# A change to a kernel

A Trainium2 kernel in raw Bass. Each change is traced through the code before it is run; then its result is given, and at the end why.

## The inputs

From the reference program:

~~~python
D_MODEL = 1024
BATCH = 1
SEQ = 512
DEPTH = 1
CHUNK = 64
QBLK = 128
ATT_HEADS = 16
ATT_HEAD_DIM = 64
ATT_WIDTH = ATT_HEADS * ATT_HEAD_DIM
POOL_WINDOWS = (2, 4, 8, 16)
POOL_GROUPS = len(POOL_WINDOWS)
POOL_WIDTH = D_MODEL
POOL_GROUP_DIM = POOL_WIDTH // POOL_GROUPS
SSM_EXPAND = 2
SSM_INNER = SSM_EXPAND * D_MODEL
SSM_HEAD_DIM = 64
SSM_HEADS = SSM_INNER // SSM_HEAD_DIM
SSM_GROUPS = 4
SSM_HEADS_PER_GROUP = SSM_HEADS // SSM_GROUPS
SSM_STATE = 128
SSM_CONV = 4
SSM_CONV_DIM = SSM_INNER + 2 * SSM_GROUPS * SSM_STATE
N_BRANCHES = 3
N_EXPERTS = 16
N_EXPERT_GROUPS = 4
EXPERTS_PER_GROUP = N_EXPERTS // N_EXPERT_GROUPS
TOP_K = 2
EXPERT_DFF = 512
MOE_BLOCK = 256
DEEPNORM_ALPHA = (2 * DEPTH) ** 0.25
DEEPNORM_BETA = (8 * DEPTH) ** -0.25
LN_EPS = 1e-5
RMS_EPS = 1e-6
IN_SPLITS = (ATT_WIDTH, ATT_WIDTH, ATT_WIDTH, ATT_HEADS, POOL_WIDTH,
             SSM_INNER, SSM_CONV_DIM, SSM_HEADS, N_BRANCHES * D_MODEL)
IN_WIDTH = sum(IN_SPLITS)
DEPTH_2 = 2
def setup_inputs(seed=0):
    out = dict(first_inputs(seed))
    for name, value in second_inputs(seed + 1).items():
        if name != "x":
            out[name + "_2"] = value
    return out
def setup_inputs(seed=0):
    import zlib
    import numpy as np
    out = dict(_drawn_inputs(seed))
    spreads = {}
    factors = {'b_forget': 44.68,
     'pool_scale': 3.384,
     'conv_b': 8.0,
     'd_skip': 6.687,
     'ssm_norm_w': 3.836,
     'b_ada': 2.943,
     'ln_ffn_b': 2.697,
     'mla_q_norm_2': 8.0,
     'mla_kv_norm_2': 8.0,
     'ssm_log_dt_2': 61.976,
     'ssm_a_re_2': 64.0,
     'ssm_a_im_2': 55.736,
     'ssm_b_re_2': 64.0,
     'ssm_b_im_2': 64.0,
     'ssm_c_re_2': 64.0,
     'ssm_c_im_2': 64.0,
     'ssm_b_glu_2': 64.0,
     'mlp_b1_2': 8.0,
     'mlp_b2_2': 6.092,
     'mod_mix_b_2': 8.0,
     'mod_ffn_b_2': 5.072,
     'ln_mix_b_2': 3.735,
     'ln_ffn_b_2': 3.889}
    for name, (base, spread) in spreads.items():
        noise = np.random.default_rng([zlib.crc32(name.encode()), seed]).standard_normal(out[name].shape)
        drawn = base * np.exp(spread * noise) if base else spread * noise
        out[name] = __import__('jax').numpy.asarray(drawn.astype(out[name].dtype))
    for name, factor in factors.items():
        out[name] = (out[name] * factor).astype(out[name].dtype)
    return out
~~~

## The kernel

This version passes the check below. Parts that the changes do not touch are left out, as marked.

~~~python
from contextlib import ExitStack, contextmanager
import math
import concourse.bass as bass
from concourse import mybir
F32 = mybir.dt.float32
I32 = mybir.dt.int32
F32R = mybir.dt.float32r
ALU = mybir.AluOpType
ACT = mybir.ActivationFunctionType
AX = mybir.AxisListType
P = 128
D = 1024
KD = D // P
T = 512
TB = T // P
STRIP = 512
FT = STRIP // P
HALF = STRIP // 2
HT = HALF // P
HEADS, HD = 16, 64
G_SSM, R_SSM, P_SSM, N_SSM = 4, 8, 64, 128
# ... lines 22 to 39 left out
KE = DFF // P
# ... lines 41 to 45 left out
MLA_HEADS, NOPE, ROPE, VD = 8, 128, 64, 128
QL, KVL = 256, 128
GC, STATE = 16, 64
# ... lines 49 to 79 left out
class Steps:
    def __init__(self, eng, sem, base=0):
        self.eng, self.sem, self.base, self.n = eng, sem, base, 0
# ... lines 83 to 92 left out
class Kernel:
    def __init__(self, nc, stack, ins):
        self.nc, self.stack, self.ins = nc, stack, ins
        self.finished = []
        self.qkv_loaded = [stack.enter_context(nc.semaphore(f"qkv_loaded{slot}")) for slot in range(2)]
        self.raw_loaded = [stack.enter_context(nc.semaphore(f"raw_loaded{slot}")) for slot in range(4)]
        self.raw_base = [0] * 4
        self.ssm_loaded = [stack.enter_context(nc.semaphore(f"ssm_loaded{slot}")) for slot in range(4)]
        self.x_kept_loaded = stack.enter_context(nc.semaphore("x_kept_loaded"))
        self.rows_zeroed = stack.enter_context(nc.semaphore("rows_zeroed"))
        self.x_stored = stack.enter_context(nc.semaphore("x_stored"))
        self.x_back = stack.enter_context(nc.semaphore("x_back"))
        self.c_loaded = stack.enter_context(nc.semaphore("s5_c_loaded"))
        self.small_loaded = stack.enter_context(nc.semaphore("small_loaded"))
        self.ps = stack.enter_context(nc.psum_tensor("banks", [P, 8, 512], F32))
    def sb(self, name, shape, dt=F32, stack=None):
        row = 4 * math.prod(shape[1:])
        return (stack or self.stack).enter_context(self.nc.sbuf_tensor(name, shape, dt, align_bytes=ALIGN if row >= ALIGN else 32))
    @contextmanager
    def stage(self, name, *sems, primed=()):
        with ExitStack() as stack:
            s = {x: stack.enter_context(self.nc.semaphore(f"{name}_{x}")) for x in sems}
            self.primed = [(s[x], primed.count(x)) for x in dict.fromkeys(primed)]
            with self.nc.Block() as block:
                yield block, s, lambda n, shape, dt=F32: self.sb(f"{name}_{n}", shape, dt, stack)
            self.finished = list(s.values())
# ... lines 119 to 126 left out
def constant_tiles(k):
# ... lines 128 to 144 left out
    k.forget_store = k.nc.dram_tensor("forget_store", (HEADS, T), F32, kind="Internal").ap()
    k.col = lambda name, j=0: k.cols[:, places[name][0] + j:places[name][0] + j + 1]
DT_ROW = 32
GATED = DT_ROW + G_SSM * R_SSM
FIRST_ROWS = ("c", "b_ada", "pool_scale", "conv_b", "ssm_norm_w", "ln_mix_g", "ln_mix_b")
def opening_stage(k, plain, xt, xn, qkv):
    ps, places, w_in, w_ada = k.ps, k.places, k.ins["w_in"][0], k.ins["w_ada"][0]
# ... lines 152 to 158 stand in the diff
                 "root_done", "scaled", "n_turned", "n_copied", "exp_done", "silu_step", "silu_done", *(f"strip{n}" for n in range(2 * STRIPS)),
                 "vec_step", "silu_spread", "strips_done", "strips_copied", "strips_turned", "mod_step", "forget_loaded", "w_high", "w_low", "h_act", "h_dve",
                 "h_high", "h_low", "products_done") as (block, s, sb):
        rows = sb("rows", [P, groups, P])
        sig = sb("sig", [P, 2, KD])
        silu_wide, strip_rows = sb("silu_wide", [P, KD, GROUP]), sb("strip_rows", [P, STRIP])
        sq, q = sb("sq", [P, D]), sb("q", [P, QS, T])
        total, mean, var, rstd = (sb(n, [P, TB]) for n in ("total", "mean", "var", "rstd"))
        last_half = sb("last_half", [P, HK, STRIP])
        f_raw, f_parts = sb("f_raw", [P, KD, GATED]), sb("f_parts", [P, 2, KD, GATED], F32R)
        spare = plain.rearrange("p v k t -> p (v k t)")
        size = HK * STRIP
        def half_strip(n):
            if n < 3:
                return k.mod_w[n]
            if n < 7:
                return spare[:, (n - 3) * size:(n - 2) * size].rearrange("p (k n) -> p k n", k=HK)
            return last_half[:]
# ... lines 177 to 187 left out
                eng.dma_start(dst, a).then_inc(sem, 16)
        later_rows = [name for name in places if name not in FIRST_ROWS]
        @block.sync
        def _(sp):
            k.clear(sp)
            for b in range(TB):
# ... lines 194 to 202 stand in the diff
        @block.gpsimd
        def _(pool):
            pool.memset(rows[:], 0.0).then_inc(s["rows_zeroed"], 1)
            pool.memset(k.ident[:], 0.0).then_inc(s["pool_step"], 1)
            pool.memset(k.ones[:], 1.0).then_inc(s["pool_step"], 1)
            pool.memset(k.future_mask[:], 0.0).then_inc(s["pool_step"], 1)
# ... lines 209 to 219 left out
        def _(pe):
# ... lines 221 to 229 left out
                    pe.wait_ge(s["n_copied"], c - 3)
                for b in range(TB):
                    pe.wait_ge(s["scaled"], b + 1)
                    mm = pe.transpose(ps[:, c % 4, b * P:(b + 1) * P], xt[:, b, c * P:(c + 1) * P], k.ident[:])
                mm.then_inc(s["n_turned"], 1)
            def strips(half):
# ... lines 236 to 243 stand in the diff
                    mm.then_inc(s["strips_done"], 1)
            def turn_strips():
                pe.wait_ge(s["strips_copied"], 1)
                for f in range(FT):
                    mm = pe.transpose(ps[:, 6, f * P:(f + 1) * P], strip_rows[:, f * P:(f + 1) * P], k.ident[:])
                mm.then_inc(s["strips_turned"], 1)
# ... lines 250 to 282 left out
        def _(act):
# ... lines 284 to 294 left out
            act.dma_start(f_raw[:, :, 0:DT_ROW], columns(w_in, F0, DT_ROW)).then_inc(s["forget_loaded"], 16)
            act.dma_start(f_raw[:, :, DT_ROW:], columns(w_in, DT0, GATED - DT_ROW)).then_inc(s["forget_loaded"], 16)
# ... lines 297 to 395 left out
def load_qkv(k, sp, i):
    for j, first in enumerate((Q0, K0, V0)):
        sp.dma_start(k.qkv_raw[:, i % 2, j], columns(k.ins["w_in"][0], first + i * P, P)).then_inc(k.qkv_loaded[i % 2], 16)
def strip(k, slot, kt=KD):
    return k.w[:, slot, :].rearrange("p (k n) -> p k n", k=kt)
def columns(w, first, n=STRIP):
    return w[:, bass.ds(first, n)].rearrange("(k p) n -> p k n", p=P)
class Halves:
    def __init__(self, k, stack):
        self.k = k
        self.raw_loaded = [stack.enter_context(k.nc.semaphore(f"half_loaded{slot}")) for slot in range(4)]
        self.high_done, self.low_done, self.half_used = (stack.enter_context(k.nc.semaphore(f"half_{x}")) for x in ("high", "low", "used"))
        w_in, o = k.ins["w_in"][0], D // HALF
        gate = lambda branch: [columns(w_in, GATE0 + branch * D + n * HALF, HALF) for n in range(o)]
        rows = lambda w, first: [columns(w[first:first + D, :], n * HALF, HALF) for n in range(o)]
        self.sources, self.first = [], {}
        for name, group in (("merge_att", gate(0)), (None, rows(k.ins["w_attn_o"][0], 0)), ("pool", rows(w_in[:, U0:U0 + D], 0)), (None, gate(1)),
                            ("merge_ssm", gate(2)), (None, rows(k.ins["w_ssm_o"][0], 0)), (None, rows(k.ins["w_ssm_o"][0], D)),
                            ("mix_out", rows(k.ins["w_out"][0], 0))):
            if name:
                self.first[name] = len(self.sources)
            self.sources += group
# ... lines 418 to 422 left out
    def load(self, sp, n):
        if n >= 4:
            sp.wait_ge(self.low_done, n - 3)
        sp.dma_start(raw_half(self.k, n), self.sources[n]).then_inc(self.raw_loaded[n % 4], 16)
# ... lines 427 to 436 left out
        for kk in range(KD):
# ... lines 438 to 454 left out
class SplitProducts:
    SEMS = ("raw_loaded0", "raw_loaded1", "raw_loaded2", "raw_loaded3", "high_done", "low_done", "half_used", "x_high", "x_low")
    PRIMED = ("low_done", "half_used")
    def __init__(self, k, s, sb, parts=None):
        self.k, self.s = k, s
        self.parts = sb("w_parts", [P, 2, 2, KD, HALF], F32R) if parts is None else parts
# ... lines 461 to 463 left out
    def load(self, sp, n, src, base=0):
        if n >= 4:
            sp.wait_ge(self.s["low_done"], 1 + base + n - 3)
        elif not isinstance(base, int):
            sp.wait_ge(self.s["low_done"], 1 + base)
        sp.dma_start(self.raw(n), src).then_inc(self.s[f"raw_loaded{n % 4}"], 16)
# ... lines 470 to 493 left out
class SplitLinear(SplitProducts):
    HALVES = D // HALF
    def __init__(self, k, block, s, sb, w, x=None, then=None, x_parts=None, ahead=None, parts=None):
# ... lines 497 to 517 left out
        for kk in range(KD):
# ... lines 519 to 528 left out
        for kk in range(KD):
# ... lines 530 to 618 left out
def attention_stage(k, o, scratch, parts, halves, spare):
# ... lines 620 to 622 left out
    MOD_SLOTS, MOD_HALVES = 3, 6
    MOD_STRIPS, MOD_KD = MOD_HALVES // 2, KD // 2
    MOD_TILES = MOD_STRIPS * FT
    GROUP = 32
    mod_matrices = (k.ins["mod_mix_w_2"], k.ins["mod_ffn_w_2"])
    with k.stage("attention", "bias_loaded", "forget_step", "forget_act", "w_high", "w_low", "proj_done", "proj_copied", "v_turned", "v_copied",
# ... lines 629 to 647 left out
        def _(sp):
            k.clear(sp)
            def load_mod(m):
                i, j = m // MOD_HALVES, m % MOD_HALVES
                st, half = (j, 0) if i == final else (j // 2, j % 2)
                if m >= MOD_SLOTS:
                    sp.wait_ge(s["mod_used"], m - MOD_SLOTS + 1)
                sp.dma_start(mod_w[m % MOD_SLOTS], half_strip(i, st, half)).then_inc(s[f"mod_loaded{m % MOD_SLOTS}"], 16)
            def half_strip(i, st, half):
                layer, strip_no = i // (pairs // 2), i % (pairs // 2) * MOD_STRIPS + st
                rows = slice(half * MOD_KD * P, (half + 1) * MOD_KD * P)
                w = mod_matrices[strip_no // (3 * D // STRIP)][layer][rows, :]
                return columns(w, strip_no % (3 * D // STRIP) * STRIP)
            def load_forget(i):
                src = k.forget_store[2 * i:2 * i + 2, :].rearrange("(o h) t -> o h t", o=1).to_broadcast([P, 2, T])
                sp.dma_start(f_rows[:, i % 2], src).then_inc(s[f"f_loaded{i % 2}"], 16)
# ... lines 664 to 675 left out
            for i in range(pairs):
                for j in range(MOD_HALVES):
# ... lines 678 to 686 left out
                    if i == final - 1 and j >= MOD_SLOTS:
                        st = j - MOD_SLOTS
                        sp.dma_start(late[st], half_strip(final, st, 1)).then_inc(s[f"late_loaded{st}"], 16)
# ... lines 690 to 698 left out
        def _(pe):
            def project(i, j, first, last):
                bank = (4, 5, 7)[j] if i == 0 else 7
                if first == 0:
                    pe.wait_ge(s["w_low"], 3 * i + j + 1)
                    if i > 0 and j == 0:
                        pe.wait_ge(s["v_copied"], i)
# ... lines 706 to 742 left out
            def weigh(i, b):
                if b == 0:
                    pe.wait_ge(s["v_copied"], i + 1)
# ... lines 746 to 761 left out
            def sum_late(half, mine):
                for kk in mine:
                    for st in range(MOD_STRIPS):
                        if kk == 0 and half == 1:
                            pe.wait_ge(s[f"late_loaded{st}"], 16)
                        elif kk == 0:
                            pe.wait_ge(s[f"mod_loaded{st}"], 16 * (MOD_HALVES * final // MOD_SLOTS + 1))
# ... lines 769 to 814 left out
        def _(act):
# ... lines 816 to 820 left out
            def evict(i, j):
                act.wait_ge(s["proj_done"], 3 * i + j + 1)
                dst = (qt[:, i % 2, :], kt[:, i % 2, :], vt)[j]
                src = ps[:, (4, 5, 7)[j] if i == 0 else 7, :]
                act.activation(dst, src, ACT.Copy, scale=-HD ** -0.5 if j == 0 else 1.0).then_inc(s["proj_copied"], 1)
            def copy_values(i):
                act.wait_ge(s["v_turned"], i + 1)
                act.activation(v[:, i % 2], ps[:, 7, :].rearrange("p (b n) -> p b n", b=TB), ACT.Copy).then_inc(s["v_copied"], 1)
# ... lines 829 to 848 left out
            def copy_mod(i):
# ... lines 850 to 853 left out
                src = ps[:, 4:6, HALF:].rearrange("p e (f n) -> p e f n", f=HT)[:, :, :, 0:MOD_STRIPS * GROUP:GROUP]
# ... lines 855 to 867 left out
            for kk in range(KD):
                act.activation(silu_wide[:, kk, :], k.ones[:, 0:GROUP], ACT.Copy, scale=k.silu_c[:, 1, kk:kk + 1]).then_inc(s["silu_wide"], 1)
# ... lines 870 to 976 left out
NC_SSM = 2 + KG
def ssm_tiles():
    tiles = [("conv", 0, c) for c in range(NC_SSM)]
    for i in range(G_SSM):
        ahead = [("conv", i + 1, c) for c in range(NC_SSM)] if i + 1 < G_SSM else []
# ... lines 982 to 988 left out
class count:
    def __init__(self):
        self.at = 0
# ... lines 992 to 997 left out
def ssm_stage(k, ys, halves, plain):
# ... lines 999 to 1014 left out
    with k.stage("ssm", "w_high", "w_low", "tile_done", "u_copied", "conv_step", "conv_done",
# ... lines 1016 to 1058 left out
        def _(sp):
            k.clear(sp)
            loaded = count()
# ... lines 1062 to 1509 left out
ADA_FIRST, ADA_STRIPS = 4, 8
class LaterStrips:
    def __init__(self, k, s, sb):
        self.k, self.s, self.w = k, s, k.ins["w_ada"][0]
        self.HK = KD // 2
        self.ring = sb("ada_ring", [P, 2, self.HK, STRIP])
        self.acc = sb("ada_acc", [P, ADA_STRIPS // 2, STRIP])
    def load(self, sp, n):
        s, HK = self.s, self.HK
        if n >= 2:
            sp.wait_ge(s["ada_used"], n - 1)
        src = columns(self.w[n % 2 * HK * P:(n % 2 + 1) * HK * P, :], (ADA_FIRST + n // 2) * STRIP)
        sp.dma_start(self.ring[:, n % 2], src).then_inc(s[f"ada_loaded{n % 2}"], 16)
    def matvec(self, dve, st):
        s, HK = self.s, self.HK
# ... lines 1525 to 1528 left out
        for kk in range(KD):
# ... lines 1530 to 1545 left out
        for st in range(n):
# ... lines 1547 to 1569 left out
    last = branch == 2
# ... lines 1571 to 1725 left out
def pool_stage(k, halves, pooled, merged):
# ... lines 1727 to 1731 left out
    with k.stage("pool", "zeroed", "zeros_ready", "counted", "copied", "vec_step", "windowed", "w_loaded", "gate_ready", "tile_done",
# ... lines 1733 to 1807 left out
        def _(dve):
            step = Steps(dve, s["vec_step"])
            def window_means(n):
                for c in tiles(n):
                    g = c // gk
                    dve.wait_ge(s["copied"], c + 1)
                    src, bufs = u[:, c, :], (a, b)
                    for j in range(g + 1):
                        dst = bufs[j % 2]
                        step(dve.tensor_tensor(dst[:, PAD:], src[:, PAD:], src[:, PAD - 2 ** j:PAD + T - 2 ** j], ALU.add))
                        src = dst[:, :]
# ... lines 1819 to 1934 left out
class Router:
    ROOM = 2048
    def __init__(self, k):
        self.k = k
        at = (k.nc.sbuf_top - self.ROOM) // ALIGN * ALIGN
        self.wide = k.nc.alloc_sbuf_tensor_at("router_wide", [P, KD, WIDE], F32, offset=at)
        self.br = k.nc.alloc_sbuf_tensor_at("router_b", [P, NE], F32, offset=at + 4 * KD * WIDE)
    def load(self, sp, loaded):
        sp.dma_start(self.wide[:, :, SHIFT:SHIFT + NE], self.k.ins["w_router"].rearrange("(k p) n -> p k n", p=P)).then_inc(loaded, 16)
        sp.dma_start(self.br[:], self.k.ins["b_router"].rearrange("(o n) -> o n", o=1).to_broadcast([P, NE])).then_inc(loaded, 16)
# ... lines 1945 to 1954 left out
class Experts:
    def __init__(self, k, stack):
        self.k = k
        sem = lambda n: k.stack.enter_context(k.nc.semaphore(n))
        self.weights = [k.sb(f"weights{j}", [P, TB], F32, stack) for j in range(2)]
        self.slots = [k.sb(f"slots{j}", [P, TB], I32, stack) for j in range(2)]
        self.plan = k.sb("plan", [1, SPILL + 1], I32, stack)
        self.xg = k.sb("expert_x", [P, 2, D], stack=stack)
        self.xt, self.xt_plain = shared(k, "expert_xt", [P, 2, KD, P], stack)
        self.parts, self.plain = shared(k, "expert_parts", [P, 2 * EH, KE * STRIP], stack)
        self.rows = k.rows.rearrange("(p n) d -> p n d", p=P)
        self.scattered, self.high_done, self.low_done, self.up_used, self.down_used = (
            sem(n) for n in ("rows_scattered", "expert_high", "expert_low", "expert_up_used", "expert_down_used"))
        self.x_loaded = [sem(f"expert_x_loaded{n}") for n in range(2)]
        self.raw_loaded = [sem(f"expert_loaded{h}") for h in range(EH)]
        self.y_gathered = [sem(f"y_gathered{b}") for b in range(TB)]
        order = [(0, h) for h in range(4)]
        for n in range(NS):
            order += [(n + 1, h) for h in range(4) if n + 1 < NS] + [(n, h) for h in (4, 5)]
        self.done = {at: i + 1 for i, at in enumerate(order)}
# ... lines 1975 to 1982 left out
    def load(self, sp, n, h, e=None):
        if n:
            sp.wait_ge(self.low_done, self.done[n - 1, h])
        w = self.k.ins[("w_exp_gate", "w_exp_up", "w_exp_down")[h // 2]][0]
        w = w[n:n + 1] if e is None else w[bass.ds(e, 1)]
        if h < 4:
            src = w.rearrange("e (p k) n -> p (e k) n", p=P)[:, h % 2 * KE:(h % 2 + 1) * KE, :]
        else:
            src = w.rearrange("e (k p) n -> p (e k) n", p=P)[:, :, h % 2 * STRIP:(h % 2 + 1) * STRIP]
        sp.dma_start(self.raw(h).rearrange("p (k n) -> p k n", k=KE), src).then_inc(self.raw_loaded[h], 16)
# ... lines 1993 to 2017 left out
        for kk in range(KE):
# ... lines 2019 to 2022 left out
def routing_stage(k, m, mod_rows, router):
# ... lines 2024 to 2028 left out
    with k.stage("routing", "consts_ready", "centred", "x_copied", "x_kept", "n_ready", "rows_ready", "rows_loaded", "wide_loaded", "scaled", "x_ready", "y_turned",
# ... lines 2030 to 2102 left out
        def _(pe):
# ... lines 2104 to 2109 left out
            def first_rows(h):
                pe.matmul(ps[:, 6 + h, :], turn[:], ys[:, 0, h * STRIP:(h + 1) * STRIP], start=True, stop=False)
                pe.matmul(ps[:, 6 + h, :], pair_rows[:], row_pair[:, h * STRIP:(h + 1) * STRIP], start=False, stop=True).then_inc(s["h_turned"], 1)
# ... lines 2113 to 2164 left out
        def _(act):
# ... lines 2166 to 2177 left out
            def keep(n):
                h, b = n // TB, n % TB
                act.activation(xt[:, b, h * STRIP:(h + 1) * STRIP], ps[:, y_bank(n), :], ACT.Copy).then_inc(s["x_copied"], 1)
# ... lines 2181 to 2347 left out
def experts_stage(k, m, mod_rows):
    ps = k.ps
    w1, w3, w2 = k.ins["w_exp_gate"][0], k.ins["w_exp_up"][0], k.ins["w_exp_down"][0]
    with ExitStack() as tiles, k.stage("experts", "x_turned", "x_high", "x_low", "sig_done", "gated", "hidden_done", "hidden_turned", "hidden_high", "hidden_low",
# ... lines 2352 to 2364 left out
        def _(sp):
# ... lines 2366 to 2383 left out
            with sp.Fori(0, SPILL - 1) as n, sp.If(n < blocks):
# ... lines 2385 to 2388 left out
                sp.dma_start(strip(k, 0), w1[bass.ds(e, 1)].rearrange("e (p k) n -> p (e k) n", p=P)).then_inc(s["spill_loaded0"], 16)
                sp.wait_ge(s["up_done"], 1 + n)
                sp.dma_start(strip(k, 1), w3[bass.ds(e, 1)].rearrange("e (p k) n -> p (e k) n", p=P)).then_inc(s["spill_loaded1"], 16)
                sp.wait_ge(m.low_done, EH * NS)
                sp.wait_ge(s["down_done"], 1 + 2 * n)
                sp.dma_start(strip(k, 2, KE), w2[bass.ds(e, 1)].rearrange("e (k p) n -> p (e k) n", p=P)).then_inc(s["spill_loaded2"], 16)
        @block.tensor
        def _(pe):
# ... lines 2397 to 2428 left out
            with pe.Fori(0, SPILL - 1) as n, pe.If(n < blocks):
# ... lines 2430 to 2432 left out
                for slot, done, loaded in ((0, "gate_done", "spill_loaded0"), (1, "up_done", "spill_loaded1")):
                    pe.wait_ge(s[loaded], 16 * (n + 1))
# ... lines 2435 to 2451 left out
        def _(act):
# ... lines 2453 to 2458 left out
            def copy_y(n, half):
# ... lines 2460 to 2462 left out
                act.activation(y[:, n % 2, half * STRIP:(half + 1) * STRIP], ps[:, 5 + half, :], ACT.Copy).then_inc(s["y_copied"], 1)
# ... lines 2464 to 2500 left out
            with act.Fori(0, SPILL - 1) as n, act.If(n < blocks):
# ... lines 2502 to 2510 left out
                act.activation(y[:, 0, 0:STRIP], ps[:, 5, :], ACT.Copy).then_inc(s["y_copied0"], 1)
# ... lines 2512 to 2518 left out
        def _(dve):
# ... lines 2520 to 2561 left out
            with dve.Fori(0, SPILL - 1) as n, dve.If(n < blocks):
# ... lines 2563 to 2573 left out
                dve.tensor_copy(y[:, 0, STRIP:], ps[:, 6, :]).then_inc(s["y_copied1"], 1)
def combine_stage(k, m, mod_rows, latent):
    ps = k.ps
    with k.stage("combine", "first_scaled", "added", "vec_step", "mean_ready", "squared", "log_done", "root_done", "normed", "turned",
# ... lines 2578 to 2594 left out
        def _(dve):
# ... lines 2596 to 2599 left out
            for b in range(TB):
                x = rows[0][:, b, :]
                dve.wait_ge(s["first_scaled"], b + 1)
                step(dve.scalar_tensor_tensor(out=x, in0=rows[1][:, b, :], scalar=m.weights[1][:, b:b + 1], in1=x, op0=ALU.mult, op1=ALU.add))
# ... lines 2604 to 2622 left out
        def _(act):
            act.preload_act_table_set("natural_log_exp_and_others")
            def first_scaled(b):
                act.wait_ge(m.y_gathered[b], 32)
                x = rows[0][:, b, :]
                act.activation(x, x, ACT.Copy, scale=m.weights[0][:, b:b + 1]).then_inc(s["first_scaled"], 1)
# ... lines 2629 to 2652 left out
    step(dve.tensor_scalar(out, out, offset, None, ALU.add))
    step(dve.tensor_scalar(out, out, PI_SAFE, -PI_SAFE, ALU.min, ALU.max))
class LatentLoads:
    WIDTH = QL + KVL + ROPE
    def __init__(self, k):
        self.k = k
        self.done = k.stack.enter_context(k.nc.semaphore("latent_loaded"))
# ... lines 2660 to 2666 stand in the diff
                 "root_done") as (block, s, sb):
        wl = loads.w
        pos_i, pos = sb("pos_i", [1, T], I32), sb("pos", [1, T])
        freq = sb("freq", [1, ROPE])
        angle, turns = sb("angle", [ROPE, T]), sb("turns", [ROPE, T])
        sq = sb("sq", [P, 3, T])
        root = sb("root", [P, 2, T])
        raw, swapped = sb("raw", [ROPE, T]), sb("swapped", [ROPE, T])
        NORMS = ((QL, 0, 2, "mla_q_norm_2"), (KVL, 2, 1, "mla_kv_norm_2"))
        @block.sync
# ... lines 2677 to 2682 stand in the diff
                pool.memset(freq[:, j:j + 1], ROPE_THETA ** (-2.0 * (j % half) / ROPE)).then_inc(s["freq_ready"], 1)
        @block.tensor
        def _(pe):
            def project(c):
                n = P if c < 3 else ROPE
                for kk in range(KD):
                    if c == 0:
# ... lines 2690 to 2698 left out
            pe.wait_ge(loads.done, 16)
            project(0)
            pe.wait_ge(s["freq_ready"], ROPE)
            pe.wait_ge(s["pos_ready"], 1)
            pe.matmul(ps[0:ROPE, 0, :], freq[:], pos[:], start=True, stop=True).then_inc(s["angle_done"], 1)
# ... lines 2704 to 2709 left out
        def _(act):
# ... lines 2711 to 2713 left out
            act.activation(sin[:], angle[:], ACT.Sin).then_inc(s["sin_done"], 1)
            act.activation(cos[:], cos[:], ACT.Sin).then_inc(s["sin_done"], 1)
# ... lines 2716 to 2728 left out
        def _(dve):
# ... lines 2730 to 2736 left out
            step(dve.tensor_copy(raw[:], ps[0:ROPE, 0, :]))
            reduced_angle(step, dve, angle[:], turns[:], raw[:], 0.0)
            reduced_angle(step, dve, cos[:], turns[:], raw[:], math.pi / 2)
            dve.wait_ge(s["sin_done"], 2)
            step(dve.tensor_scalar(sin[0:half, :], sin[0:half, :], -1.0, None, ALU.mult))
            dve.wait_ge(s["proj_done"], 3)
            rotate(step, dve, k_pe, ps[0:ROPE, 4, :], raw, swapped, cos, sin, 1.0)
            for j, (_, first, n, norm) in enumerate(NORMS):
                dve.wait_ge(s["root_done"], j + 1)
                for c in range(n):
                    dst = cq[:, c, :] if j == 0 else ckv[:]
# ... lines 2748 to 2750 left out
def rotate(step, dve, out, src, raw, swapped, cos, sin, scale, last=None):
    half = ROPE // 2
    step(dve.tensor_scalar(swapped[0:half, :], src[half:ROPE], scale, None, ALU.mult))
    step(dve.tensor_scalar(swapped[half:ROPE, :], src[0:half], scale, None, ALU.mult))
    step(dve.tensor_tensor(swapped[:], swapped[:], sin[:], ALU.mult))
    step(dve.scalar_tensor_tensor(out=raw[:], in0=src, scalar=scale, in1=cos[:], op0=ALU.mult, op1=ALU.mult))
    ins = dve.tensor_tensor(out[:], raw[:], swapped[:], ALU.add)
    if last is None:
# ... lines 2759 to 2771 stand in the diff
        self.p, self.pt = sb("p_tiles", [P, 3, T]), sb("pt_tiles", [P, 2, T])
# ... lines 2773 to 2786 stand in the diff
            k.clear(sp)
# ... lines 2788 to 2801 stand in the diff
                    mm = pe.matmul(ps[0:ROPE, 7, :], u.wq[:, i % 2, c, NOPE:], cq[:, c, :], start=(c == 0), stop=(c == u.nq - 1))
                mm.then_inc(s["qp_done"], 1)
            def query(i):
                if i:
                    pe.wait_ge(s["v_copied"], i)
                for c in range(u.nq):
                    mm = pe.matmul(ps[:, 6, :], u.wq[:, i % 2, c, 0:NOPE], cq[:, c, :], start=(c == 0), stop=(c == u.nq - 1))
                mm.then_inc(s["qn_done"], 1)
            def key(i):
                pe.wait_ge(s["rotated"], i + 1)
                pe.matmul(ps[:, 7, :], u.wkv[:, i % 2, 0:NOPE], ckv[:], start=True, stop=True).then_inc(s["kn_done"], 1)
            def value(i):
                pe.wait_ge(s["qn_copied"], i + 1)
                for b in range(TB):
                    mm = pe.matmul(ps[:, 6, b * P:(b + 1) * P], ckv[:, b * P:(b + 1) * P], u.wkv[:, i % 2, NOPE:], start=True, stop=True)
                mm.then_inc(s["v_done"], 1)
            def logits(g):
                i, n = g // TB, u.width(g)
                if g % TB == 0:
                    pe.wait_ge(s["qn_copied"], i + 1)
                    pe.wait_ge(s["kn_copied"], i + 1)
# ... lines 2823 to 2825 left out
                pe.matmul(ps[:, g % 3, 0:n], u.qp[:, i % 2, n - P:n], k_pe[:, 0:n], start=False, stop=True).then_inc(s["scores_done"], 1)
# ... lines 2827 to 2833 left out
            def weigh(g):
                i, b = g // TB, g % TB
                pe.wait_ge(s["turned_copied"], g + 1)
                pe.wait_ge(s["v_copied"], i + 1)
# ... lines 2838 to 2868 left out
        def _(act):
            def copy_query(i):
                act.wait_ge(s["qn_done"], i + 1)
                if i >= 2:
                    act.wait_ge(s["scores_done"], TB * (i - 1))
                act.activation(u.qn[:, i % 2, :], ps[:, 6, :], ACT.Copy, scale=scale).then_inc(s["qn_copied"], 1)
            def copy_key(i):
                act.wait_ge(s["kn_done"], i + 1)
                if i >= 2:
                    act.wait_ge(s["scores_done"], TB * (i - 1))
                act.activation(u.kn[:, i % 2, :], ps[:, 7, :], ACT.Copy).then_inc(s["kn_copied"], 1)
            def copy_value(i):
                act.wait_ge(s["v_done"], i + 1)
                if i >= 2:
                    act.wait_ge(s["weighed"], TB * (i - 1))
                act.activation(u.v[:, i % 2], ps[:, 6, :].rearrange("p (b n) -> p b n", b=TB), ACT.Copy).then_inc(s["v_copied"], 1)
# ... lines 2885 to 2914 left out
        def _(dve):
            step = Steps(dve, s["rope_step"])
            def rotated(i):
                dve.wait_ge(s["qp_done"], i + 1)
# ... lines 2919 to 2935 left out
            def hand_over(i):
# ... lines 2937 to 2940 left out
                dve.tensor_tensor(o_parts[:, 1, i, :], ps[:, 5, :], high.bitcast(F32), ALU.subtract).then_inc(s["o_low"], 1)
# ... lines 2942 to 2957 left out
def first_half(k, sp, n, w):
    sp.dma_start(raw_half(k, n), columns(w, n * HALF, HALF)).then_inc(k.raw_loaded[n], 16)
# ... lines 2960 to 2962 left out
class TokenNorm:
# ... lines 2964 to 2966 left out
    def __init__(self, k, s, name, bank, sq, d_sum, q_sum):
        self.k, self.x, self.sq, self.d_sum, self.q_sum = k, k.x, sq, d_sum, q_sum
        self.shift, self.mean, self.var = (k.ps[:, bank + j, :] for j in range(3))
        self.s = {x: s[f"{name}_{x}"] for x in self.SEMS}
        self.rstd = d_sum
# ... lines 2972 to 3017 left out
        before = self.x[:, 0, :] if c == 1 else self.d_sum
# ... lines 3019 to 3024 left out
        before = self.sq[:, 0, :] if c == 1 else self.q_sum
# ... lines 3026 to 3055 left out
def tail_stage(k, layer, w_mix, x_parts, big, divided, out=None, ahead=None, beside=None):
    ps, w1, w2 = k.ps, k.ins["mlp_w1_2"][layer], k.ins["mlp_w2_2"][layer]
    mix, ffn, last = 48 + 24 * layer, 96 + 24 * layer, out is not None
    STEPS, RES = 2, KD // HT
    HK = K2 // STEPS
# ... lines 3061 to 3067 left out
    with k.stage(name, "high_done", "low_done", "tile_done", "cols_step", "x_scaled", "evicted", "h_done", "x_high", "x_low", "x_ready",
# ... lines 3069 to 3078 left out
        loads = [k.raw_base[slot] for slot in range(4)]
# ... lines 3080 to 3155 left out
        def _(pe):
# ... lines 3157 to 3188 left out
            for n in range(EXTRA + 1, N):
                i, m = of(n)
                if m < UP:
                    if m >= 4:
                        pe.wait_ge(s["relu_done"], HK * i + HT * (m - 3))
# ... lines 3194 to 3196 left out
                else:
                    g, chunk = (m - UP) // 2, (m - UP) % 2
                    pe.wait_ge(s["hidden_low"], HK * i + KD * (chunk + 1))
                    pe.wait_ge(s["relu_done"], HK * i + HT * (g + 5))
# ... lines 3201 to 3205 left out
            if ahead is not None:
                for kk in range(KD):
                    if kk % ahead.HK == 0:
                        pe.wait_ge(s["next_low"], kk // ahead.HK + 1)
# ... lines 3210 to 3221 left out
        def _(act):
            def high(n):
                act.wait_ge(k.raw_loaded[n % 4], 16 * (loads[n % 4] + n // 4 + 1))
# ... lines 3225 to 3246 left out
            def hidden_high(n):
                i, m = of(n)
                for c in range(m * HT, (m + 1) * HT):
                    act.wait_ge(s["squared"], HK * i + c + 1)
# ... lines 3251 to 3326 left out
        def _(dve):
# ... lines 3328 to 3362 left out
            def hidden_low(n):
                i, m = of(n)
                for c in range(m * HT, (m + 1) * HT):
                    dve.wait_ge(s["hidden_high"], HK * i + c + 1)
# ... lines 3367 to 3423 left out
class S5Tables:
    def __init__(self, k, decay):
        room = k.big_plain.rearrange("p v c t -> p (v c t)")
        n = S5_CHUNK * S5_TILES * GC
        self.c_t = k.w[:].rearrange("p r (l j c) -> p r l j c", l=S5_CHUNK, j=S5_TILES)
        self.b_t = room[:, 0:2 * n].rearrange("p (r h j s) -> p r h j s", r=2, h=2, j=S5_TILES)
        self.k_t = room[:, 2 * n:3 * n].rearrange("p (l j c) -> p l j c", l=S5_CHUNK, j=S5_TILES)
        self.turn = room[:, 3 * n:3 * n + 2 * S5_TILES * S5_CHUNKS].rearrange("p (r j t) -> p r j t", r=2, j=S5_TILES)
        self.decay = decay.rearrange("p (j t) -> p j t", j=S5_TILES)
        self.responses = k.nc.dram_tensor("s5_kernels", (P, 2 * S5_TILES * GC), F32, kind="Internal").ap()
S5_PART = 8
class S5Parameters:
# ... lines 3436 to 3440 left out
    def __init__(self, k, sb):
        J, C = S5_TILES, S5_CHUNK
        self.k = k
        at = 2 * (C + 1) * J
        held = sb("s5_held", [P, at + 10 * J])
        self.power = held[:, 0:at].rearrange("p (r l j) -> p r l j", r=2, j=J)
        small = held[:, at:].rearrange("p (n j) -> p n j", j=J)
        self.b = sb("s5_b", [P, 2, J, GC])
        self.room = sb("s5_room", [P, 2 * J * GC])
        self.tmp = sb("s5_tmp", [P, J * GC // 2])
        self.rs, self.rc, self.mag, self.dt, self.angle, self.turns, self.t1, self.t2, self.coef_re, self.coef_im = (small[:, n, :] for n in range(10))
        self.spin = small[:, 3:9, :].rearrange("p (n r) j -> p n r j", r=2)
        self.b_raw = self.room[:].rearrange("p (r j c) -> p r j c", r=2, j=J)
        self.turn = self.room[:].rearrange("p (r j t) -> p r j t", r=2, j=S5_PART)
        self.v = self.room[:].rearrange("p (r j l c) -> p r j l c", r=2, j=self.V_TILES, l=C)
        self.lr, self.li = (k.cols[:, k.places[n][0]:k.places[n][0] + J] for n in ("ssm_a_re_2", "ssm_a_im_2"))
        self.turns_out = k.nc.dram_tensor("s5_rotations", (P, 2 * J * S5_CHUNKS), F32, kind="Internal").ap()
        self.v_out = k.nc.dram_tensor("s5_inputs", (P, 2 * J * C * GC), F32, kind="Internal").ap()
    def attach(self, s, dve):
        self.s, self.dve, self.step = s, dve, Steps(dve, s["vec_step"])
    def load(self, sp, s):
        k, J = self.k, S5_TILES
        for g2, side in enumerate(S5_SIDES):
            sp.dma_start(self.dt[side, :], k.ins["ssm_log_dt_2"].rearrange("l (two j) -> two l j", two=2)[g2].to_broadcast([STATE, J]),
                         allow_slow_non_contiguous=True).then_inc(s["dt_loaded"], 16)
        for r, name in enumerate(("ssm_b_re_2", "ssm_b_im_2")):
            for g2, side in enumerate(S5_SIDES):
                sp.dma_start(self.b_raw[side, r], k.ins[name][0].rearrange("(two j) s c -> two s j c", two=2)[g2]).then_inc(s["b_loaded"], 16)
# ... lines 3469 to 3545 left out
    def turn_double(self, n, last=False):
# ... lines 3547 to 3555 left out
        self.turn_double(32, last=True)
# ... lines 3557 to 3590 left out
class S5Responses:
    SEMS = ("d_loaded", "zeroed", "vec_step", "c_turned", "c_copied", "x_out", "v_loaded")
    PART = S5_PART
    def __init__(self, k, par, room, sb):
        J = S5_TILES
        self.k, self.par = k, par
        self.c_both = room.rearrange("p (r j g c) -> p r j g c", r=2, j=J, g=2)
        self.d_row = sb("s5_d_row", [P, 2, J, GC])
        self.ut = sb("s5_ut", [P, S5_TILES // 4, P])
        self.c = self.ut[:].rearrange("p j t -> p (j t)").rearrange("p (r j c) -> p r j c", r=2, j=J)
        self.c_raw = s5_c_raw(k)
# ... lines 3602 to 3608 left out
    def load(self, sp):
        k, s = self.k, self.s
        sp.dma_start(self.d_row[S5_LAST].rearrange("p g j c -> p (g j c)"), k.ins["ssm_d_2"].to_broadcast([P - 96, D])).then_inc(s["d_loaded"], 16)
        sp.dma_start(k.x_store, k.x[:].rearrange("p k t -> p (k t)")).then_inc(s["x_out"], 16)
        sp.wait_ge(s["x_out"], 16)
        self.load_v(sp, 0).then_inc(s["v_loaded"], 16)
        sp.wait_ge(s["v_loaded"], 16)
# ... lines 3616 to 3628 left out
    def copy_c(self, act):
        k, s = self.k, self.s
        for r in range(2):
            act.wait_ge(s["c_turned"], r + 1)
            src = k.ps[:, 4 + r, :].rearrange("p (j c) -> p j c", c=GC)
            act.activation(self.c[:, r], src, ACT.Copy, scale=1.0 if r == 0 else -1.0).then_inc(s["c_copied"], 1)
        act.wait_ge(s["zeroed"], 1)
        for r in range(2):
            for g2, side in enumerate(S5_SIDES):
                src = k.ps[side, 4 + r, :].rearrange("p (j c) -> p j c", c=GC)
                act.activation(self.c_both[side, r, :, g2, :], src, ACT.Copy, scale=1.0 if r == 0 else -1.0).then_inc(s["c_copied"], 1)
# ... lines 3640 to 3672 left out
def s5_stage(k, tab, par, resp, u, g, g_parts, parts, raw):
# ... lines 3674 to 3681 left out
    with k.stage("s5", "v_loaded", "turn_loaded", "zeroed", "k_done", "k_copied", "k_final", "k_stored", "k_loaded", "b_turned", "b_copied",
# ... lines 3683 to 3698 left out
        def _(sp):
# ... lines 3700 to 3706 left out
            for l in range(S5_HALF):
                for g2 in range(2):
                    at = g2 * STATE + l * GC
                    src = tab.responses[l * GC:, :].rearrange("(d c) (g n) -> g c d n", c=GC, g=2)[g2]
                    sp.dma_start(tab.k_t[at:at + GC, 0:C - l].rearrange("p l j c -> p l (j c)"), src).then_inc(s["k_loaded"], 16)
            sp.wait_ge(s["k_done"], 4)
            sp.dma_start(raw, columns(k.ins["ssm_w_glu_2"][0], 0, HALF)).then_inc(s["raw_loaded"], 16)
# ... lines 3714 to 3722 left out
        def _(pe):
# ... lines 3724 to 3733 left out
            def turn_b(n):
                v = resp.v(n)
                for i in range(4):
# ... lines 3737 to 3741 left out
                    for j in range(JQ):
                        for side in sides:
                            src = v[r][side, j, S5_HALF * h:S5_HALF * (h + 1), :].rearrange("p l c -> p (l c)")
# ... lines 3745 to 3823 left out
        def _(act):
# ... lines 3825 to 3854 left out
            def copy_out(b):
                for n in range(2):
                    act.wait_ge(s["o_turned"], 2 * b + n + 1)
                    for g2 in range(2):
                        dst = g[:, of(b)[g2], :].rearrange("p (j l) -> p l j", l=C)[:, 4 * n:4 * n + 4, :]
                        src = ps[:, 6 + n, :].rearrange("p (l g j) -> p l g j", l=4, g=2)[:, :, g2, :]
                        act.activation(dst, src, ACT.Copy).then_inc(s["copied"], 1)
# ... lines 3862 to 3970 left out
def glu_stage(k, g, g_parts, z_parts, ahead, parts):
# ... lines 3972 to 3975 left out
    with k.stage("glu", "sig_done", "gated", "z_high", "z_low", "next_high", "next_low", *SplitProducts.SEMS, primed=SplitProducts.PRIMED) as (block, s, sb):
        lin = SplitProducts(k, s, sb, parts)
        loaded = 16 * (k.raw_base[0] + 1)
# ... lines 3979 to 4002 left out
        def _(act):
# ... lines 4004 to 4016 left out
            for n in range(N):
# ... lines 4018 to 4020 left out
                if n == N - 2:
                    act.wait_ge(k.raw_loaded[0], loaded)
# ... lines 4023 to 4046 left out
class S5Input:
    HK = KD // 2
    LOADS = 4
    def __init__(self, k, big):
        self.k, self.parts = k, big
# ... lines 4052 to 4055 left out
    def load(self, sp, n):
        w = self.k.ins["ssm_w_in_2"][0]
        rows, cols = slice(n % 2 * self.HK * P, (n % 2 + 1) * self.HK * P), slice(n // 2 * STRIP, (n // 2 + 1) * STRIP)
        sp.dma_start(self.raw(n), w[rows, cols].rearrange("(k p) n -> p k n", p=P)).then_inc(self.k.raw_loaded[n], 16)
# ... lines 4060 to 4075 left out
def s5_in_stage(k, u, source, tab, resp):
    ps = k.ps
    LOADS, ORDER = source.LOADS, (*range(2, S5_HALF), 0, 1)
    with k.stage("s5_in", "u_done", "copied", *S5Responses.SEMS) as (block, s, sb):
        resp.place(s)
        @block.sync
        def _(sp):
            k.clear(sp)
            resp.load(sp)
# ... lines 4085 to 4111 left out
def shared(k, name, shape, stack=None):
# ... lines 4113 to 4115 left out
    return parts[:], plain[:]
def second_block(k, out, loads):
    big, k.big_plain = shared(k, "big", [P, 2, K2 // 2, T])
    k.hp2, plain = shared(k, "h_parts_second", [P, 2, KD, T])
    k.h, g = plain[:, 0], plain[:, 1]
    low_half, high_half = big[:, :, 0:KD, :], big[:, :, KD:, :]
    with ExitStack() as branch:
# ... lines 4123 to 4130 stand in the diff
    s5_input = S5Input(k, big)
    with ExitStack() as early:
        par = S5Parameters(k, lambda n, shape: k.sb(n, shape, stack=early))
        tail_stage(k, 0, k.ins["mla_w_o_2"][0], low_half, big, parts, ahead=s5_input, beside=par)
        u = late[0].rearrange("p (j g l c) -> p j g l c", j=S5_TILES, g=2, l=S5_HALF)
        both = 2 * S5_TILES * 2 * GC
        tab = S5Tables(k, late[1][:, both:])
# ... lines 4138 to 4141 left out
    glu_stage(k, g, high_half, low_half, k.ins["ssm_w_out_2"][0], parts)
    tail_stage(k, 1, k.ins["ssm_w_out_2"][0], low_half, big, parts, out=out)
def build(nc, ins, out):
    with ExitStack() as stack:
# ... lines 4146 to 4148 left out
        k.w_second = k.sb("w_second", [P, 2, KD * STRIP])
        with ExitStack() as strips:
            k.sb("w_third", [P, KD * STRIP], stack=strips)
            k.w = nc.alloc_sbuf_tensor_at("w", [P, 3, KD * STRIP], F32, offset=at)
            flat = k.w[:].rearrange("p s n -> p (s n)")
            k.qkv_raw = flat[:, 0:2 * 3 * KD * P].rearrange("p (r j k n) -> p r j k n", r=2, j=3, k=KD)
            after, size = 2 * 3 * KD * P, KD // 2 * STRIP
# ... lines 4156 to 4189 left out
_INS = ["x", "c", "w_in", "b_forget", "w_attn_o", "w_pool", "pool_scale", "conv_w", "conv_b", "dt_bias", "a_log", "d_skip",
        "ssm_norm_w", "w_ssm_o", "w_out", "w_ada", "b_ada", "ln_mix_g", "ln_mix_b", "ln_ffn_g", "ln_ffn_b", "w_router",
        "b_router", "w_exp_gate", "w_exp_up", "w_exp_down", "c_2", "positions_2", "mla_w_in_2", "mla_q_norm_2", "mla_w_qb_2",
        "mla_kv_norm_2", "mla_w_kvb_2", "mla_w_o_2", "ssm_w_in_2", "ssm_log_dt_2", "ssm_a_re_2", "ssm_a_im_2", "ssm_b_re_2",
# ... lines 4194 to 4202 left out
    arrays, ins = {}, {}
# ... lines 4204 to 4206 left out
        ins[name] = nc.dram_tensor(f"in_{name}_dram", a.shape, _mybir.dt.from_np(a.dtype), kind="ExternalInput").ap()
# ... lines 4208 to 4211 left out
~~~

## The check

Each version is built for the chip and then run in the instruction-level simulator with its race detector on. The run must end, and the outputs must be finite and agree with the reference within bounds. A version can fail by a data race, a semaphore race, a deadlock, NaN or inf, wrong values, a read of memory that it has not written, or a refusal by the build. The simulator fills memory that was never written with NaN and refuses most reads of bytes that still belong to an earlier tile. The race detector takes semaphore waits and drains, with what follows from them, as order. Queue order serves between TensorE's matmuls and transposes, except in the row-tile case below; on another engine it does not order a compute instruction's write after an earlier compute instruction's read, whatever the distance. It also counts as data races, when nothing orders them, two engines on one PSUM bank and 32-partition quadrant, reads included; two matmuls from different row tiles of one tiling mode into one bank and quadrant; and two Pool instructions in which different Q7 cores both read or both write the same 16 partitions, the cores being counted from each operand's start partition. A wait on an engine's compute instruction covers its earlier compute instructions. Most reads of SBUF or PSUM bytes last written under another tensor's name are refused, padding included.

## Change 1, to the kernel above

~~~diff
--- before.py
+++ after.py
@@ -152,7 +152,7 @@
     groups = vector_places()[1]
     rows_of = {"conv_w": "k (j p) -> (k j) p", "ssm_a_re_2": "(two j) s -> j two s", "ssm_a_im_2": "(two j) s -> j two s"}
     HK = KD // 2
-    STRIPS, GROUP = 4, P // 4
+    STRIPS, GROUP, QUARTER = 4, P // 4, 2
     QS = 4
     with k.stage("opening", "rows_zeroed", "first_rows", "rows_loaded", *(f"x_loaded{b}" for b in range(TB)), "pool_step", "consts_ready",
                  "first_turned", "params_turned", "params_copied", "block_turned", "x_copied", "summed", "mean_ready", "squared", "log_done",
@@ -194,9 +194,12 @@
                 sp.dma_start(xt[:, b, :], k.ins["x"][0, b * P:(b + 1) * P, :]).then_inc(s[f"x_loaded{b}"], 16)
             sp.wait_ge(s["rows_zeroed"], 1)
             load_rows(sp, FIRST_ROWS, s["first_rows"])
-            for n in range(2 * STRIPS):
-                src = columns(w_ada[n // STRIPS * HK * P:(n // STRIPS + 1) * HK * P, :], n % STRIPS * STRIP)
-                sp.dma_start(half_strip(n), src).then_inc(s[f"strip{n}"], 16)
+            for n in range(STRIPS):
+                sp.dma_start(half_strip(n), columns(w_ada[0:HK * P, :], n * STRIP)).then_inc(s[f"strip{n}"], 16)
+            for kk in range(0, HK, QUARTER):
+                for n in range(STRIPS):
+                    src = columns(w_ada[(HK + kk) * P:(HK + kk + QUARTER) * P, :], n * STRIP)
+                    sp.dma_start(half_strip(STRIPS + n)[:, kk:kk + QUARTER, :], src).then_inc(s[f"strip{STRIPS + n}"], 16)
             load_qkv(k, sp, 0)
             load_rows(sp, later_rows, s["rows_loaded"])
             load_qkv(k, sp, 1)
@@ -236,8 +239,8 @@
                 for kk in range(HK):
                     for st in range(STRIPS):
                         n = half * STRIPS + st
-                        if kk == 0:
-                            pe.wait_ge(s[f"strip{n}"], 16)
+                        if kk == 0 or half == 1 and kk % QUARTER == 0:
+                            pe.wait_ge(s[f"strip{n}"], 16 * (kk // QUARTER + 1))
                         mm = pe.matmul(ps[st * GROUP:(st + 1) * GROUP, 5, :], silu_wide[:, half * HK + kk, :], half_strip(n)[:, kk, :],
                                        start=(half == 0 and kk == 0), stop=(half == 1 and kk == HK - 1))
                 if half == 1:
@@ -2660,7 +2663,7 @@
         self.w = k.w_second[:, 0, 0:KD * self.WIDTH].rearrange("p (k n) -> p k n", k=KD)
     def __call__(self, sp):
         sp.dma_start(self.w, self.k.ins["mla_w_in_2"][0].rearrange("(k p) n -> p k n", p=P)).then_inc(self.done, 16)
-def latent_stage(k, loads, cq, ckv, k_pe, cos, sin):
+def latent_stage(k, loads, weights, cq, ckv, k_pe, cos, sin):
     ps = k.ps
     half = ROPE // 2
     with k.stage("latent", "freq_ready", "pos_loaded", "h_ready", "pos_ready", "angle_done", "vec_step", "sin_done", "proj_done", "sq_done", "ms_done", "log_done",
@@ -2677,6 +2680,8 @@
         def _(sp):
             k.clear(sp)
             sp.dma_start(pos_i[:], k.ins["positions_2"]).then_inc(s["pos_loaded"], 16)
+            weights.load(sp, 0)
+            weights.load(sp, 1)
         @block.gpsimd
         def _(pool):
             for j in range(ROPE):
@@ -2759,13 +2764,22 @@
         step(ins)
     else:
         ins.then_inc(last, 1)
+class LatentWeights:
+    def __init__(self, k, sb):
+        self.k = k
+        self.loaded = [k.stack.enter_context(k.nc.semaphore(f"latent_w_loaded{n}")) for n in range(2)]
+        self.wq, self.wkv = sb("latent_wq", [P, 2, QL // P, NOPE + ROPE]), sb("latent_wkv", [P, 2, NOPE + VD])
+    def load(self, sp, i):
+        ins = self.k.ins
+        sp.dma_start(self.wq[:, i % 2], columns(ins["mla_w_qb_2"][0], i * (NOPE + ROPE), NOPE + ROPE)).then_inc(self.loaded[i % 2], 16)
+        sp.dma_start(self.wkv[:, i % 2], ins["mla_w_kvb_2"][0][:, i * (NOPE + VD):(i + 1) * (NOPE + VD)]).then_inc(self.loaded[i % 2], 16)
 class LatentHeads:
     RING = 2
     LAST = MLA_HEADS * TB
-    def __init__(self, k, s, sb):
+    def __init__(self, k, s, sb, weights):
         self.k, self.s, self.ps = k, s, k.ps
         self.nq = QL // P
-        self.wq, self.wkv = sb("wq", [P, 2, self.nq, NOPE + ROPE]), sb("wkv", [P, 2, NOPE + VD])
+        self.wq, self.wkv = weights.wq, weights.wkv
         self.qn, self.kn = sb("qn", [P, 2, T]), sb("kn", [P, 2, T])
         self.qp, self.v = sb("qp", [ROPE, 2, T]), sb("v", [P, 2, TB, VD])
         self.raw, self.swapped = sb("raw", [ROPE, T]), sb("swapped", [ROPE, T])
@@ -2773,14 +2787,14 @@
         self.nmax, self.rsum, self.rinv = (sb(n, [P, self.LAST]) for n in ("nmax", "rsum", "rinv"))
     def width(self, g):
         return (g % TB + 1) * P
-def latent_attention_stage(k, cq, ckv, k_pe, cos, sin, o_parts, ahead):
+def latent_attention_stage(k, weights, cq, ckv, k_pe, cos, sin, o_parts, ahead):
     ps = k.ps
     scale = 1.0 / math.sqrt(NOPE + ROPE)
     H = MLA_HEADS
-    with k.stage("latent_attention", "w_loaded0", "w_loaded1", "qp_done", "qn_done", "kn_done", "v_done", "qn_copied", "kn_copied", "v_copied", "rope_step",
+    with k.stage("latent_attention", "qp_done", "qn_done", "kn_done", "v_done", "qn_copied", "kn_copied", "v_copied", "rope_step",
                  "rotated", "scores_done", "masked", "max_done", "exp_done", "inverted", "probs_done", "turned", "turned_copied", "weighed", "o_high",
                  "o_low") as (block, s, sb):
-        u = LatentHeads(k, s, sb)
+        u = LatentHeads(k, s, sb, weights)
         last = u.LAST
         @block.sync
         def _(sp):
@@ -2788,14 +2802,13 @@
             for i in range(H):
                 if i >= 2:
                     sp.wait_ge(s["v_done"], i - 1)
-                sp.dma_start(u.wq[:, i % 2], columns(k.ins["mla_w_qb_2"][0], i * (NOPE + ROPE), NOPE + ROPE)).then_inc(s[f"w_loaded{i % 2}"], 16)
-                sp.dma_start(u.wkv[:, i % 2], k.ins["mla_w_kvb_2"][0][:, i * (NOPE + VD):(i + 1) * (NOPE + VD)]).then_inc(s[f"w_loaded{i % 2}"], 16)
+                    weights.load(sp, i)
                 if i % 2 == 1:
                     first_half(k, sp, i // 2, ahead)
         @block.tensor
         def _(pe):
             def rope_query(i):
-                pe.wait_ge(s[f"w_loaded{i % 2}"], 32 * (i // 2 + 1))
+                pe.wait_ge(weights.loaded[i % 2], 32 * (i // 2 + 1))
                 if i:
                     pe.wait_ge(s["kn_copied"], i)
                 for c in range(u.nq):
@@ -4123,8 +4136,9 @@
         sb = lambda n, shape: k.sb(n, shape, stack=branch)
         cq, ckv, k_pe = sb("cq", [P, QL // P, T]), sb("ckv", [P, T]), sb("k_pe", [ROPE, T])
         cos, sin = sb("cos", [ROPE, T]), sb("sin", [ROPE, T])
-        latent_stage(k, loads, cq, ckv, k_pe, cos, sin)
-        latent_attention_stage(k, cq, ckv, k_pe, cos, sin, low_half, k.ins["mla_w_o_2"][0])
+        weights = LatentWeights(k, sb)
+        latent_stage(k, loads, weights, cq, ckv, k_pe, cos, sin)
+        latent_attention_stage(k, weights, cq, ckv, k_pe, cos, sin, low_half, k.ins["mla_w_o_2"][0])
     k.vec = k.sb("vec", [P, 9, KD])
     parts, plain = shared(k, "late_parts", [P, 2, 2, KD, HALF])
     late = [plain[:, n].rearrange("p v k n -> p (v k n)") for n in range(2)]
~~~

### Trace

1. The hunks in order.
- Opening constants: `QUARTER = 2` is added; HK = KD // 2 = 4 and STRIPS = 4.
- Opening sync loads: the lower half of each strip (strips 4 to 7) goes from one DMA to two, of kk 0:2 and 2:4, both adding 16 to `strip{4+n}`.
- PE `strips(half)`: waits at kk == 0, and for half 1 also at kk == 2, with value 16 * (kk // 2 + 1).
- `latent_stage`: a `weights` argument; SP issues `weights.load` for heads 0 and 1 there.
- `LatentWeights`: new tiles `latent_wq`, `latent_wkv`, and two semaphores `latent_w_loaded0/1` on `k.stack`.
- `LatentHeads`: takes these tiles in place of its own.
- `latent_attention_stage`: `w_loaded0/1` go; loads only for i >= 2; PE waits on `weights.loaded`.
- `second_block`: builds `LatentWeights` in the branch stack.

2. Do the split loads cover the same bytes? For half 1 the source rows are (4 + kk) * 128 to (4 + kk + 2) * 128, so 512:768 and 768:1024, over columns n * 512. `columns` turns 256 rows into [128, 2, 512], and the destination `half_strip(4 + n)[:, kk:kk + 2, :]` is [128, 2, 512]. Strips 4, 5 and 6 lie in `spare` and strip 7 in `last_half`, as before. For half 0, n = 0..3 loads rows 0:512, as the old loop did with n // STRIPS = 0. Bytes and shapes agree.

3. The semaphore counts. For half 0, kk = 0 waits `strip0..3` >= 16, with one DMA each: exact. For half 1, `strip4` receives 16 from the kk 0:2 DMA and 16 from the kk 2:4 DMA, ending at 32. PE waits 16 at kk = 0 and 32 at kk = 2, then reads kk 0,1 and kk 2,3 respectively. The totals are reached, so nothing hangs.

4. Does the wait at 16 mean that the first quarter has landed? SP issues in the order strips 4,5,6,7 of kk 0:2, then strips 4,5,6,7 of kk 2:4. Nothing between the two rounds waits: the loop holds only `sp.dma_start(...)`. So both DMAs of `strip4` can be in flight together, three other DMAs apart. The Trainium skill's page on DMA bandwidth and descriptors says that a DMA's 16 comes from up to 16 engines that finish independently, that completion is not FIFO per issuing engine, and that two DMAs in flight on one semaphore let a wait for the first's count pass on increments from the second.

5. Run it on `strip4`. The first DMA has landed on, say, 13 engines; the second has finished on 3 of the fast engines. The count is 16, and PE passes `pe.wait_ge(s["strip4"], 16)` and reads `half_strip(4)[:, 0, :]` while three engines' partitions of it are unwritten. Does another wait order it? PE's earlier waits are on `strip0..3` and, for later strips, on their own semaphores; none names completion of the first `strip4` DMA alone. Both DMAs also issue from one queue, but the same page says descriptors through one engine are not ordered in completion, and nothing orders DMAs across the 16 engines. Thus the value 16 can be met by different increments: a semaphore race. The second wait, 32, is the full total and is sound. The other strips, 5 to 7, have the same exposure.

6. Could PE be so late that both quarters always land first? That would need an ordering wait, and the printed PE lines give only the strip waits; time alone is not order to the detector. The middle of `opening_stage` is left out, but an unseen line cannot order the two DMAs in the SP loop, whose lines are printed whole.

7. The latent weights' semaphores: each head's load adds 16 + 16 to `loaded[i % 2]`, and PE waits 32 * (i // 2 + 1). Head 0 needs 32 from exactly two DMAs, both counted fully. Head 2 adds to the same semaphore, but only after `sp.wait_ge(s["v_done"], 1)`, which PE raises after `rope_query(0)` has waited for 32. So at each wait the only increments in sight are those that make up the total; head 7 waits 128 on slot 1 in the same way. This use is sound, and contrasts with step 5.

8. Overwrite of a weight slot: load(2) writes slot 0 after `v_done` >= 1. `value(0)` is the last reader of slot 0 once `qn_copied` >= 1 holds, and query 0 precedes that. `key(0)` issue order against `value(0)` sits in a left-out line, but the `i >= 2` wait is unchanged.

9. Names and lifetime: `latent_wq` and `latent_wkv` are opened in `branch` and live through both stages, written by the latent stage's SP and read by the next stage's PE under the same name. Does `k.clear(sp)` of the second stage clear `loaded`? `finished` holds the stage's own semaphores, and these are on `k.stack`. Growth in the latent stage is 2*2*192*4 + 2*256*4 = 5120 bytes per partition, and the total cannot be formed here. Both transfers are plain DMAs issued from SP without a cast, legal on HWDGE.

10. Weighing: the latent hunks trace clean. The opening stage comes first in the program, and its wait at 16 on `strip4..7` can be filled by two concurrent DMAs. The consequence is also an unordered read of the strip, but the race on the semaphore is its direct form and sits in the wait itself. The forecast is a semaphore race on these strip semaphores.

Verdict before the run: it fails with a semaphore race (chance of passing: 5 in 100).

### Result

The version failed with a semaphore race.

~~~text
SemaphoreRace: PE (I-277) waits for semaphore $152 opening_strip4 >= 16, which can be met by SP (I-73) (incremented it to 16) and also by SP (I-77) (incremented it to 32): on hardware the wait may pass after either.
~~~

## Trying a fix

Step 5 found this fault: PE (I-277) waits for $152 opening_strip4 >= 16, while SP (I-73) and SP (I-77) are its two quarter DMAs. Strips 5 to 7 share it. Each quarter needs its own semaphore, which keeps the split and the early start.

~~~diff
--- before.py
+++ after.py
@@ -157,5 +157,5 @@
     with k.stage("opening", "rows_zeroed", "first_rows", "rows_loaded", *(f"x_loaded{b}" for b in range(TB)), "pool_step", "consts_ready",
                  "first_turned", "params_turned", "params_copied", "block_turned", "x_copied", "summed", "mean_ready", "squared", "log_done",
-                 "root_done", "scaled", "n_turned", "n_copied", "exp_done", "silu_step", "silu_done", *(f"strip{n}" for n in range(2 * STRIPS)),
+                 "root_done", "scaled", "n_turned", "n_copied", "exp_done", "silu_step", "silu_done", *(f"strip{n}" for n in range(3 * STRIPS)),
                  "vec_step", "silu_spread", "strips_done", "strips_copied", "strips_turned", "mod_step", "forget_loaded", "w_high", "w_low", "h_act", "h_dve",
                  "h_high", "h_low", "products_done") as (block, s, sb):
@@ -200,5 +200,5 @@
                 for n in range(STRIPS):
                     src = columns(w_ada[(HK + kk) * P:(HK + kk + QUARTER) * P, :], n * STRIP)
-                    sp.dma_start(half_strip(STRIPS + n)[:, kk:kk + QUARTER, :], src).then_inc(s[f"strip{STRIPS + n}"], 16)
+                    sp.dma_start(half_strip(STRIPS + n)[:, kk:kk + QUARTER, :], src).then_inc(s[f"strip{(1 + kk // QUARTER) * STRIPS + n}"], 16)
             load_qkv(k, sp, 0)
             load_rows(sp, later_rows, s["rows_loaded"])
@@ -241,5 +241,5 @@
                         n = half * STRIPS + st
                         if kk == 0 or half == 1 and kk % QUARTER == 0:
-                            pe.wait_ge(s[f"strip{n}"], 16 * (kk // QUARTER + 1))
+                            pe.wait_ge(s[f"strip{kk // QUARTER * STRIPS + n}"], 16)
                         mm = pe.matmul(ps[st * GROUP:(st + 1) * GROUP, 5, :], silu_wide[:, half * HK + kk, :], half_strip(n)[:, kk, :],
                                        start=(half == 0 and kk == 0), stop=(half == 1 and kk == HK - 1))
~~~

Each of strip0 to strip11 now gets one DMA of 16 and one wait for 16: kk 0:2 of the lower half uses strip4 to strip7, kk 2:4 uses strip8 to strip11. No wait can be met by another increment. Four more stage semaphores are taken, which should fit given that strip4 is $152. What remains is the later latent part, whose early loads have not yet been shown to pass. Chance of passing: 88 in 100.

The patched version passed the check.

The pass confirms that with one DMA per semaphore in the opening strips the race is gone, and that the latent hunks hold along with it; the latent hunks were not tested alone, and the patched version was not run on a chip. The patch cures the fault: PE can still start on kk 0:2 before kk 2:4 has landed. It adds no wait and gives up only four more stage semaphores.

## Why change 1 failed

The rule is in the Trainium skill's DMA page: a DMA's 16 is posted by engines that finish independently, and two DMAs in flight on one semaphore can fill the count early. The skill reports stale partitions from this on trn2, so a chip could read strip bytes that have not landed; not run here. Before the change each strip semaphore had a single DMA.

The trace in hindsight. The forecast was right. Steps 4 and 5 decided it.

One sentence of step 6 is false: the printed PE lines do not give only the strip waits, since they also wait on `n_copied`, `scaled` and `strips_copied`. Step 5's account of PE's earlier waits does not name the first two either; whether they come before the strip waits depends on left-out lines. None of these counts a strip DMA, so the forecast is untouched. The patched version keeps the latent hunks of steps 7 to 9, so the doubts there, including the 5120 bytes whose total was not formed and the left-out body of `k.clear`, close for the check.

To carry over. When one DMA is split into several on the same semaphore, check whether any wait asks for less than the sum of the increments in flight; if so, each part that is waited for separately needs its own semaphore, or the later part must be ordered after that wait or after the earlier part's completion.
